# A change to a kernel

A Trainium2 kernel in Tile for eight cores. Each change is traced through the code before it is run; then its result is given, and at the end why.

## The inputs

From the reference program:

~~~python
D_MODEL = 1024
BATCH = 1
SEQ = 1024
DEPTH = 4
N_MIXERS = 3
BLOCK_Q = 128
EPS = 1e-6
GLA_HEADS = 4
GLA_KEY_DIM = D_MODEL // 2
GLA_VAL_DIM = D_MODEL
GLA_DK = GLA_KEY_DIM // GLA_HEADS
GLA_DV = GLA_VAL_DIM // GLA_HEADS
GLA_GATE_RANK = 16
GLA_GATE_NORMALIZER = 16.0
GLA_CHUNK = 64
GLA_IN = 2 * GLA_KEY_DIM + 2 * GLA_VAL_DIM + GLA_GATE_RANK
MLA_HEADS = 16
MLA_Q_RANK = 256
MLA_KV_RANK = 128
MLA_NOPE = 128
MLA_ROPE = 64
MLA_V = 128
MLA_WIDTH = MLA_HEADS * MLA_V
MLA_IN = MLA_Q_RANK + MLA_KV_RANK + MLA_ROPE + MLA_WIDTH
ROPE_THETA = 10000.0
SB_HEADS = 16
SB_HEAD_DIM = 64
SB_WIDTH = SB_HEADS * SB_HEAD_DIM
SB_IN = 4 * SB_WIDTH
N_GLA_LAYERS = (DEPTH + 2) // 3
N_MLA_LAYERS = (DEPTH + 1) // 3
N_SB_LAYERS = DEPTH // 3
kernel_name = "interleaved_gla_mla_stickbreaking_trunk"
_drawn_inputs = setup_float32
def setup_float32(seed: int = 0) -> dict:
    key = jax.random.key(0)
    ks = jax.random.split(key, 20)
    def w(k, shape, fan_in):
        return jax.random.normal(k, shape, jnp.float32) * (fan_in ** -0.5)
    def gain(k, shape):
        return 1.0 + 0.01 * jax.random.normal(k, shape, jnp.float32)
    nA, nB, nC = N_GLA_LAYERS, N_MLA_LAYERS, N_SB_LAYERS
    return {
        "x": jax.random.normal(ks[0], (BATCH, SEQ, D_MODEL), jnp.float32),
        "norm_g": gain(ks[1], (DEPTH, D_MODEL)),
        "final_g": gain(ks[2], (D_MODEL,)),
        "gla_w_in": w(ks[3], (nA, D_MODEL, GLA_IN), D_MODEL),
        "gla_w_gate2": w(ks[4], (nA, GLA_GATE_RANK, GLA_KEY_DIM), GLA_GATE_RANK),
        "gla_b_gate": 0.1 * jax.random.normal(ks[5], (nA, GLA_KEY_DIM), jnp.float32),
        "gla_norm_g": gain(ks[6], (nA, GLA_DV)),
        "gla_w_out": w(ks[7], (nA, GLA_VAL_DIM, D_MODEL), GLA_VAL_DIM),
        "mla_w_in": w(ks[8], (nB, D_MODEL, MLA_IN), D_MODEL),
        "mla_q_norm_g": gain(ks[9], (nB, MLA_Q_RANK)),
        "mla_kv_norm_g": gain(ks[10], (nB, MLA_KV_RANK)),
        "mla_w_uq": w(ks[11], (nB, MLA_Q_RANK, MLA_HEADS * (MLA_NOPE + MLA_ROPE)), MLA_Q_RANK),
        "mla_w_ukv": w(ks[12], (nB, MLA_KV_RANK, MLA_HEADS * (MLA_NOPE + MLA_V)), MLA_KV_RANK),
        "mla_w_out": w(ks[13], (nB, MLA_WIDTH, D_MODEL), MLA_WIDTH),
        "sb_w_in": w(ks[14], (nC, D_MODEL, SB_IN), D_MODEL),
        "sb_w_out": w(ks[15], (nC, SB_WIDTH, D_MODEL), SB_WIDTH),
    }
def setup_float32(seed=0):
    import zlib
    import numpy as np
    out = dict(_drawn_inputs(seed))
    spreads = {}
    factors = {'norm_g': 2.99,
     'final_g': 5.568,
     'gla_norm_g': 6.571,
     'mla_q_norm_g': 8.0,
     'mla_kv_norm_g': 8.0}
    for name, (base, spread) in spreads.items():
        noise = np.random.default_rng([zlib.crc32(name.encode()), seed]).standard_normal(out[name].shape)
        drawn = base * np.exp(spread * noise) if base else spread * noise
        out[name] = __import__('jax').numpy.asarray(drawn.astype(out[name].dtype))
    for name, factor in factors.items():
        out[name] = (out[name] * factor).astype(out[name].dtype)
    return out
def setup_inputs():
    return {k: jnp.asarray(v).astype(jnp.bfloat16) for k, v in setup_float32(0).items()}
~~~

## The kernel

This version passes the check below. Parts that the changes do not touch are left out, as marked.

~~~python
import contextlib
import numpy as np
import ml_dtypes
import concourse.bass as bass
from concourse import mybir
from concourse.libnrt import PhysicalAddress, get_dma_mask_from_physical
from concourse.replica_groups import logical_to_physical_core_id
DT = mybir.dt.bfloat16
H = mybir.dt.float16
F32 = mybir.dt.float32
AF = mybir.ActivationFunctionType
ALU = mybir.AluOpType
# ... lines 13 to 21 left out
        self.prio, self.delay, self.after, self.pen, self.kind = prio, delay, after, pen, kind
# ... lines 23 to 69 left out
def _consts():
# ... lines 71 to 79 left out
    cm = (s <= t).astype(np.float64)
# ... lines 81 to 85 left out
    packed = np.concatenate([ident, 0.5 * ident, m1, cm, mla_neg, sb_neg, ntri, nones, mend, m2], axis=1)
# ... lines 87 to 107 left out
def _build(tc, nc, ins, out, wp, ap, kp):
# ... lines 109 to 143 left out
    ident, _, m1, cm, mla_neg, sb_neg, ntri, nones, mend = (cst[:, 128 * i:128 * i + 128] for i in range(9))
# ... lines 145 to 173 left out
    def bcast_row(src, n, name):
        t = wp.tile([128, n], DT, name=name)
        small_load(out=t[:], in_=src.to_broadcast([128, n]))
        return t
    gB = [None] * 5
    def load_gain(i):
        src = ins["norm_g"][i:i + 1, :] if i < 4 else ins["final_g"][:].unsqueeze(0)
        t = wp.tile([128, 1024], DT, name="gain", tag="gain", bufs=2)
        (nc.sync.dma_start if i == 0 else wload)(out=t[:], in_=src.to_broadcast([128, 1024]))
# ... lines 183 to 319 left out
    def rstd_of(ssq, n, width, eps=EPS):
        ms = kp.tile([128, n], F32, name="ms", tag="ms", bufs=4)
        nc.vector.tensor_scalar(ms[:], ssq, 1.0 / width, eps, op0=ALU.mult, op1=ALU.add)
# ... lines 323 to 325 left out
    def warm(n):
        p = b1([128, 512])
        for i in range(n):
            nc.tensor.matmul(p[:], ident16, cst16[:], start=i == 0, stop=i == n - 1)
    class Norm:
        def __init__(self, gb, slot=None):
# ... lines 332 to 334 left out
            self.junk = kp.tile([128, 512], DT, name="junk", tag="junk", bufs=1)
# ... lines 336 to 338 left out
        def piece(self, i, add, gain=None):
            o, n = SPL[i]
            sl = slice(o, o + n)
            if gain is None:
                gain = self.gb[:, sl]
            if add is not None:
                nc.vector.tensor_tensor(out=x[:, sl], in0=x[:, sl], in1=add, op=ALU.add)
                src = x[:, sl]
            else:
                src = xb[:, sl]
            nc.scalar.activation(self.junk[:, 0:n], src, AF.Square, scale=1.0 / 512, accum_out=self.ssq[:, i:i + 1])
            nc.vector.scalar_tensor_tensor(out=self.xg[:, sl], in0=src, scalar=0.0625, in1=gain,
                                           op0=ALU.mult, op1=ALU.mult)
# ... lines 352 to 354 left out
        def tr(self, i):
# ... lines 356 to 360 left out
            if i == 0:
                nc.scalar.copy(self.raw[:, c:c + m], pt[:])
# ... lines 363 to 386 left out
        def last(self):
            self.tr(2)
            self.dg = kp.tile([128, 128], H, name="ndg", tag="dg", bufs=4)
            nc.vector.tensor_scalar(self.dg[:], ident16, self.r[:], None, op0=ALU.mult)
        def rows(self):
# ... lines 392 to 394 left out
            nc.scalar.copy(rB[:], p[:])
        def norm_T(self, *engs):
            rB = self.rB
            hT = kp.tile([128, 8, 128], H, name="hT", tag="hT")
            for c, eng in zip((0, 4), engs):
                eng.tensor_tensor(out=hT[:, c:c + 4], in0=self.raw[:, c:c + 4],
                                        in1=rB[:].unsqueeze(1).to_broadcast([128, 4, 128]), op=ALU.mult)
            return hT
    def transpose_to(dst, src, n):
        for c in range(0, n, 4):
            m = min(4, n - c)
            pt = b1([128, m, 128], H)
            for i in range(m):
                nc.tensor.transpose(pt[:, i], src[:, 128 * (c + i):128 * (c + i) + 128], ident16)
            if c % 8 == 0:
                nc.vector.tensor_copy(dst[:, c:c + m], pt[:])
            else:
                nc.scalar.copy(dst[:, c:c + m], pt[:])
    def out_proj(lhs, w, groups, gb, slot, gains=(None,) * 3):
        po = [b1([128, 512]) for _ in range(3)]
        last = groups[-1][-1]
        first = groups[0][0]
        nm = Norm(gb, slot)
        for ks in groups:
            for i, (o, n) in enumerate(SPL):
                for k in ks:
                    nc.tensor.matmul(po[i][:, 0:n], lhs(k), w(k)[:, o:o + n], start=k == first, stop=k == last)
        nm.pieces([po[i][:, 0:n] for i, (o, n) in enumerate(SPL)], gains)
        return nm
    def gla(nm, w, gb, first, slot, hook):
        alT = kp.tile([17, 128], H, name="alT", tag="alT", bufs=1)
        at = s2(14, [128, 4, 128], H)
        snd2 = s2(8, [128, 8, 128], H)
        nc.gpsimd.memset(alT[:], 1.0)
        nc.gpsimd.memset(at[64:128, :, 0:64], 0.0)
# ... lines 430 to 440 left out
        if not first:
            kmm(range(8))
        if first:
            nm.rows()
            for t, f in ((hident, 0.5), (xident, 512.0), (oident, 8.0)):
                nc.gpsimd.tensor_scalar(t, ident16, f, None, op0=ALU.mult)
# ... lines 447 to 449 left out
        if not first:
            nm.rows()
        nc.vector.tensor_tensor(out=alT[0:16], in0=pa[:], in1=nm.rB[0:16], op=ALU.mult)
        hT = nm.norm_T(nc.gpsimd, nc.vector if first else nc.gpsimd)
        pv = {}
        v = s2(3, [128, 1024], H)
        def vmm(o, n, ks, evac=True):
# ... lines 457 to 460 left out
            if ks[-1] == 7 and evac:
                nc.scalar.activation(v[:, o:o + n], pv[o][:], AF.Copy, scale=nm.r[:])
# ... lines 463 to 466 left out
        if first:
# ... lines 468 to 471 left out
        if not first:
            nc.scalar.activation(k16[:], pk[:], AF.Copy, scale=nm.r[:])
# ... lines 474 to 476 left out
        nc.scalar.activation(sp[:], pz[:], AF.Softplus, scale=-1.0)
        if first:
# ... lines 479 to 492 left out
        def em_ep(pc):
            cq = s2(0, [128, 4, 128], F32)
            em = s2(17 if first else 1, [128, 4, 128], F32)
            ep = s2(2, [128, 4, 128], F32)
            nc.vector.tensor_scalar(cq[:], pc[:], 42.0, -42.0, op0=ALU.min, op1=ALU.max)
            nc.scalar.activation(em[:], cq[:], AF.Exp, scale=-1.0)
# ... lines 499 to 505 left out
        if first:
# ... lines 507 to 513 left out
        nc.vector.scalar_tensor_tensor(out=kdec[:], in0=pk[:], scalar=nm.r[:], in1=ed[:], op0=ALU.mult, op1=ALU.mult)
        if first:
            em, ep = em_ep(pc)
            vall(range(3, 8))
            nc.scalar.activation(k16[:], pk[:], AF.Copy, scale=nm.r[:])
# ... lines 519 to 522 left out
        nc.vector.tensor_copy(
            snd[:, :, 64:65].rearrange("p (h e) o -> p h e o", e=2),
            eaux[:, :, 6:7].unsqueeze(2).to_broadcast([128, 4, 2, 1]))
        if first:
            for h in range(4):
                o = 256 * h
                src = pv[0][:, o:o + 256] if h < 2 else pv[o][:]
                if h < 2:
                    nc.scalar.activation(v[:, o:o + 256], src, AF.Copy, scale=nm.r[:])
                else:
                    nc.vector.tensor_scalar(v[:, o:o + 256], src, nm.r[:], None, op0=ALU.mult)
            parts = ((0, 1, nc.scalar.copy), (2, 1, nc.vector.tensor_copy), (1, 1, nc.scalar.copy),
                     (3, 1, nc.vector.tensor_copy))
        else:
            vmm(512, 256, range(8))
            vmm(768, 256, range(8))
            parts = ((0, 2, nc.vector.tensor_copy), (2, 1, nc.scalar.copy), (3, 1, nc.scalar.copy))
# ... lines 540 to 542 left out
        for h0, m, copy in parts:
# ... lines 544 to 547 left out
            last = copy(sndb[:, 2 * h0:2 * h0 + 2 * m, 0:128], p[:].rearrange("p h (e c) -> p (h e) c", e=2))
        if not first:
# ... lines 550 to 552 left out
        if first:
# ... lines 554 to 559 left out
        nc.vector.tensor_tensor(out=kf[:], in0=pkT[:], in1=em[:], op=ALU.mult)
        khi = s2(0, [128, 2, 4, 128])
        klo = s2(17, [128, 2, 4, 128])
        nc.scalar.copy(khi[:, 0], kf[:])
        kx = s2(12, [128, 2, 4, 64], H)
        qf = s2(1, [128, 4, 128], F32)
        nc.gpsimd.tensor_tensor(out=kx[:, 0], in0=kf[:, :, 0:64],
                                in1=eaux[:, :, 4:5].to_broadcast([128, 4, 64]), op=ALU.mult)
        nc.gpsimd.tensor_tensor(out=klo[:, 0], in0=kf[:], in1=khi[:, 0], op=ALU.subtract)
        qt = s2(15, [128, 4, 128], H)
        def q_scaled():
            nc.vector.scalar_tensor_tensor(out=qf[:], in0=pqT[:], scalar=128.0 ** -0.5, in1=ep[:],
                                           op0=ALU.mult, op1=ALU.mult)
            nc.scalar.copy(khi[:, 1], qf[:])
            if not first:
                kx_q()
                klo_q(nc.gpsimd)
            for h in range(4):
                for e in range(2):
                    sl = slice(64 * e, 64 * e + 64)
                    nc.scalar.activation(qt[:, h, sl], qf[:, h, sl], AF.Copy, scale=eaux[:, h, e:e + 1])
        def kx_q():
            nc.gpsimd.tensor_tensor(out=kx[:, 1], in0=qf[:, :, 64:128],
                                    in1=eaux[:, :, 5:6].to_broadcast([128, 4, 64]), op=ALU.mult)
        def klo_q(eng):
            eng.tensor_tensor(out=klo[:, 1], in0=qf[:], in1=khi[:, 1], op=ALU.subtract)
        if not first:
            q_scaled()
        nc.vector.tensor_copy(snd2[:, 1], rcvb[:, 0, 0:128])
        for r in range(2, 8):
            for e in range(2):
                sl = slice(64 * e, 64 * e + 64)
                nc.vector.scalar_tensor_tensor(out=snd2[:, r, sl], in0=snd2[:, r - 1, sl],
                                               scalar=rcv[:, r - 1, 64:65], in1=rcvb[:, r - 1, sl],
                                               op0=ALU.mult, op1=ALU.add)
            if r == 5 and first:
                q_scaled()
        n = cc.remote_dma_broadcast_einops(sin[:], snd2[:], remote_sem=cc.sems[1], rearrange="R p S c -> S p R c")
        cc.wait_inc(cc.sems[1], n, acquire=[sin[:]])
        coll.__exit__(None, None, None)
        if first:
            kx_q()
            klo_q(nc.vector)
        sgT = s2(4, [128, 8, 128], H)
        pgs = {}
        gates = []
        def gate(m0, n):
            for m in range(m0, m0 + n):
                c = m // 4 * 4
                if c not in pgs:
                    pgs[c] = b1([128, 4, 128])
                for k in range(8):
                    nc.tensor.matmul(pgs[c][:, m - c], w.part[3][:, k, 128 * m:128 * m + 128], hT[:, k],
                                     start=k == 0, stop=k == 7)
                if m - c == 3:
                    gate_th(c)
        def gate_k(c, ks):
            if c not in pgs:
                pgs[c] = b1([128, 4, 128])
            for k in ks:
                for m in range(4):
                    nc.tensor.matmul(pgs[c][:, m], w.part[3][:, k, 128 * (c + m):128 * (c + m) + 128], hT[:, k],
                                     start=k == 0 and m == 0, stop=k == 7 and m == 3, skip_group_check=True)
            if ks[-1] == 7:
                gate_th(c)
        def gate_th(c):
            th = s2(5, [128, 4, 128], H) if c == 0 else s2(11, [128, 4, 128], H)
            nc.scalar.activation(th[:], pgs[c][:], AF.Tanh, scale=0.5)
            gates.append((c, th, pgs[c]))
        def diag_of(i, h, rs):
            dg = kp.tile([128, 128], H, name="odg", tag="dg", bufs=4)
            if i:
                nc.scalar.activation(dg[:], oident, AF.Copy, scale=rs[:, h:h + 1])
            else:
                nc.vector.tensor_scalar(dg[:], oident, rs[:, h:h + 1], None, op0=ALU.mult)
            return dg
        def gate_ends(n):
            for _ in range(n):
                c, th, p = gates.pop(0)
                nc.vector.scalar_tensor_tensor(out=sgT[:, c:c + 4], in0=th[:], scalar=1.0, in1=p[:],
                                               op0=ALU.add, op1=ALU.mult)
        if first:
            gate_k(0, range(0, 6))
        else:
            gate(0, 6)
        pat = b1([128, 4, 128])
        for h in range(4):
            for e in range(2):
                sl = slice(64 * e, 64 * e + 64)
                trip = [(khi, khi), (klo, khi), (khi, klo)]
                for i, (ka, qa) in enumerate(trip):
# ... lines 651 to 671 stand in the diff
        gssq = kp.tile([128, 4], F32, name="gssq", tag="gssq")
        junk = kp.tile([128, 256], DT, name="gjunk", tag="gjunk", bufs=1)
        junk2 = kp.tile([128, 256], DT, name="gjunk2", tag="junk", bufs=1)
        og = s2(2, [128, 1024], H)
        ogT = kp.tile([128, 8, 128], H, name="ogT", tag="hT")
        gn = kp.tile([128, 2], F32, name="gn32", tag="gn32", bufs=1)
# ... lines 678 to 692 stand in the diff
        dgs = [diag_of(h // 2, h % 2, rs[h // 2]) for h in range(4)]
        if not first:
            warm(2)
        for b in range(2):
            pt = b1([128, 4, 128])
            for k in range(4 * b, 4 * b + 4):
# ... lines 699 to 704 stand in the diff
                                               in1=sgT[:, sl], op0=ALU.mult, op1=ALU.mult)
        gains = (None,) * 3
        if first:
            gp = [b1([128, 512]) for _ in range(2)]
# ... lines 709 to 715 stand in the diff
        pg = b1([128, 4, 128])
        for i in range(4):
            for k in range(8):
                nc.tensor.matmul(pg[:, i], wgt[:, k, 128 * (c + i):128 * (c + i) + 128], hT[:, k],
                                 start=k == 0, stop=k == 7)
        th = s2(11 + (c // 4) % 2, [128, 4, 128], H)
        nc.scalar.activation(th[:], pg[:], AF.Tanh, scale=0.5)
        def end():
            nc.vector.scalar_tensor_tensor(out=dst, in0=th[:], scalar=1.0, in1=pg[:], op0=ALU.add, op1=ALU.mult)
        return end
    def mla(nm, w):
        latT = wp.tile([128, 4, 8, 128], H, name="latT", tag="gla_w1")
        coll = tc.collective(replica_groups=G8, shared_outs=[latT[:]], sems=2)
        cc = coll.__enter__()
        lat = kp.tile([128, 512], H, name="lat", tag="s2_7", bufs=1)
        lsnd = kp.tile([128, 4, 128], H, name="lsnd", tag="s2_8", bufs=1)
        plA, plB = b1([128, 256]), b1([128, 256])
        def lmm(p, o, ks):
            for k in ks:
                nc.tensor.matmul(p[:], nm.raw[:, k], w.lat[:, k, o:o + 256], start=k == 0, stop=k == 7)
        mla_swaps(w)
        nm.last()
        lmm(plA, 256, range(8))
        nm.rows()
        lmm(plB, 0, range(8))
        warm(2)
        epx = kp.tile([128, 1], F32, name="epx", tag="epx")
        nc.vector.tensor_scalar(epx[:], nm.ms[:], EPS, None, op0=ALU.mult)
        junk = kp.tile([128, 256], DT, name="gjunk", tag="gjunk", bufs=1)
        t1 = kp.tile([128, 64], F32, name="t1", tag="t1", bufs=1)
        t2 = kp.tile([128, 64], F32, name="t2", tag="t2", bufs=1)
        ssq = kp.tile([128, 2], F32, name="lssq", tag="lssq")
        sgT = [s2(15 + i, [128, 8, 128], H) for i in range(2)]
        def lat_T(a):
            pt = b2([128, 2, 128], H)
            for i in range(2):
                o = 256 * a + 128 * i
                nc.tensor.transpose(pt[:, i], lat[:, o:o + 128], ident16)
            return nc.scalar.copy(lsnd[:, 2 * a:2 * a + 2], pt[:])
        nc.scalar.activation(junk[:, 0:128], plA[:, 0:128], AF.Square, accum_out=ssq[:, 1:2])
        nc.scalar.activation(junk[:], plB[:], AF.Square, accum_out=ssq[:, 0:1])
        rA = rstd_of(ssq[:, 1:2], 1, 128.0, epx[:])
        for t, o in ((t1, 0), (t2, 64)):
            nc.vector.scalar_tensor_tensor(out=t[:], in0=plA[:, 128 + o:192 + o], scalar=nm.r[:], in1=w.tok[:, o:o + 64],
                                           op0=ALU.mult, op1=ALU.mult)
        for i in range(2):
            nc.vector.tensor_tensor(out=lat[:, 384 + 64 * i:448 + 64 * i], in0=t1[:], in1=t2[:], op=ALU.add)
        nc.vector.scalar_tensor_tensor(out=lat[:, 256:384], in0=plA[:, 0:128], scalar=rA[:], in1=w.gkv[:],
                                       op0=ALU.mult, op1=ALU.mult)
        rB = rstd_of(ssq[:, 0:1], 1, 256.0, epx[:])
        hT = nm.norm_T(nc.vector, nc.gpsimd)
        mla_rope_cols(w)
        nc.vector.scalar_tensor_tensor(out=lat[:, 0:256], in0=plB[:], scalar=rB[:], in1=w.gq[:],
                                       op0=ALU.mult, op1=ALU.mult)
        lat_T(1)
        warm(4)
        last = lat_T(0)
        for i in (1, 0):
            n = cc.remote_dma_broadcast_einops(latT[:, 2 * i:2 * i + 2], lsnd[:, 2 * i:2 * i + 2],
                                               remote_sem=cc.sems[i], repeat="R p k t -> S p k R t")
        for i in (1, 0):
            cc.wait_inc(cc.sems[i], n, acquire=[latT[:, 2 * i:2 * i + 2]])
        coll.__exit__(None, None, None)
        cfg.behind = last
        cfg.depth = 3
        load_mla_rest(w)
        load_sb_qkv(ws)
        load_gain(3)
        lt = latT[:].rearrange("p k r t -> p k (r t)")
        qn = [s2(h, [128, 1024], H) for h in range(2)]
        kn = [s2(2 + h, [128, 1024], H) for h in range(2)]
        qr = [s2(4, [128, 1024], H), s2(17, [128, 1024], H)]
        nc.gpsimd.memset(qr[0][64:128], 0.0)
        nc.gpsimd.memset(qr[1][0:64], 0.0)
        vv = [s2(13 + i, [128, 4, 256], H) for i in range(2)]
        wv = w.ukv[:].rearrange("p (h x) -> p h x", h=2)[:, :, 128:256]
        rec, osnds = [], []
        for h in range(2):
            osnds.append(s2(9 + 2 * h, [128, 8, 128], H))
            rec.append(s2(10 + 2 * h, [128, 8, 128], H))
# ... lines 796 to 802 left out
        def copy(dst, src, scale=None):
            def fn(eng):
                if eng == "act":
                    if scale is None:
                        nc.scalar.copy(dst(), src())
                    else:
                        nc.scalar.mul(dst(), src(), scale)
                elif scale is None:
                    nc.vector.tensor_copy(dst(), src())
                else:
                    nc.vector.tensor_scalar(dst(), src(), scale, None, op0=ALU.mult)
            return fn
        def evac(n, dst, src, dep, scale=None, prio=0, engs=("act", "dve")):
            durs = {"act": 0.055 + 0.00083 * n, "dve": 0.07 + 0.00104 * n}
            o = op(copy(dst, src, scale), {e: durs[e] for e in engs}, [dep], prio=prio)
# ... lines 818 to 855 left out
        def add_rope(c, prio):
            sl = slice(512 * c, 512 * c + 512)
            ms = []
            ts = K()
            for i, (wt, off) in enumerate(((w.qr, 0), (w.qs, 1024))):
                t = K()
                o = op(mm_q(wt, 0, c, t), {"pe": 1024 * COL}, acq="b1", after=T_Q, prio=prio)
                def mul(eng, t=t, i=i, off=off):
                    d = s2((6 if c else 8) - 1 + i, [128, 512], H)
                    setattr(ts, "ab"[i], d)
                    nc.vector.tensor_tensor(out=d[:], in0=t.p[:], in1=w.tab[:, off + 512 * c:off + 512 * c + 512], op=ALU.mult)
# ... lines 867 to 869 left out
            for h in range(2):
                def add(eng, h=h):
                    hs = slice(64 * h, 64 * h + 64)
                    (nc.vector if eng == "dve" else nc.gpsimd).tensor_tensor(
                        out=qr[h][hs, sl], in0=ts.a[hs], in1=ts.b[hs], op=ALU.add)
# ... lines 875 to 891 left out
        def add_unit(u):
# ... lines 893 to 895 left out
            qs = slice(128 * i, 128 * i + 128)
# ... lines 897 to 907 left out
            def expu(eng):
                T.pe = s2(5 + u % 2, [128, 1024], H)
                T.ls = kp.tile([128, 1], F32, name="ls", tag="ls", bufs=4)
                nc.scalar.activation(T.pe[:, 0:nk], T.ps[:, 0:nk], AF.Exp, bias=T.nb[:], accum_out=T.ls[:])
            def diag(eng):
# ... lines 913 to 915 left out
                nc.vector.tensor_scalar(T.dg[:], hident, rc[:], None, op0=ALU.mult)
# ... lines 917 to 952 left out
            def pv(eng):
                T.po = b1([128, 128])
                for j in range(i + 1):
                    nc.tensor.matmul(T.po[:], vv[j // 4][:, j % 4, 128 * h:128 * h + 128], T.ptt[:, j],
                                     start=j == 0, stop=j == i)
            T.pv = op(pv, {"pe": COL * nk}, T.evs + VP, acq="b1", prio=p + 6)
            OE[h].append(evac(128, lambda: osnds[h][:, i], lambda: T.po[:], T.pv, prio=p + 7))
        for u in range(NU):
            add_unit(u)
        def gated(h):
            for i in range(2):
                nc.vector.tensor_tensor(out=rec[h][:, 4 * i:4 * i + 4], in0=rec[h][:, 4 * i:4 * i + 4],
                                        in1=sgT[i][:].rearrange("p (r h) t -> p r h t", h=2)[:, :, h], op=ALU.mult)
        def add_gate(m, after, prio):
# ... lines 967 to 972 left out
            def act(eng):
                t.th = kp.tile([128, 128], H, name="th1", tag="th1")
                nc.scalar.activation(t.th[:], t.p[:], AF.Tanh, scale=0.5)
            def end(eng):
                nc.vector.scalar_tensor_tensor(out=sgT[b][:, r], in0=t.th[:], scalar=1.0, in1=t.p[:],
                                               op0=ALU.add, op1=ALU.mult)
# ... lines 979 to 1019 left out
    def sbk(nm, w, gb):
        rk, rq, rv = s2(3, [128, 8, 128], H), s2(2, [128, 8, 128], H), s2(13, [128, 8, 128], H)
        def exchange(dst, src):
            with tc.collective(replica_groups=G8, shared_outs=[dst[:]], sems=1) as cc:
                n = cc.remote_dma_broadcast_einops(dst[:], src[:], remote_sem=cc.sems[0], rearrange="R p S t -> S p R t")
# ... lines 1025 to 1037 left out
        for c in (0, 4):
            nc.vector.tensor_tensor(out=snd[:, c:c + 4], in0=pks[c // 4][:],
                                    in1=nm.rB[:].unsqueeze(1).to_broadcast([128, 4, 128]), op=ALU.mult)
# ... lines 1041 to 1045 left out
        for c in (0, 4):
# ... lines 1047 to 1053 left out
            else:
                nc.vector.tensor_scalar(snd[:, c:c + 4], p[:], 0.125, None, op0=ALU.mult)
# ... lines 1056 to 1092 left out
        def scores(T, j, c, e, stop, accl=None):
            T.p = [b1([128, 512]) for _ in range(2)]
            for h in range(2):
                hs = slice(64 * h, 64 * h + 64)
                nc.tensor.matmul(T.p[h][:, 0:e - c], kT[hs, 128 * j:128 * j + 128], qT[hs, c:e], start=True, stop=stop)
            if accl is not None:
                lo = 128 * j
                for h in range(2):
                    hs = slice(64 * h, 64 * h + 64)
# ... lines 1102 to 1141 left out
        for j in range(7, -1, -1):
# ... lines 1143 to 1159 left out
            if j < 7:
                n = 896 - 128 * j
                for h in range(2):
                    lo_s, hi_s = slice(64 * h, 64 * h + 64), slice(64 - 64 * h, 128 - 64 * h)
# ... lines 1164 to 1180 left out
        for b in range(2):
            t = K()
            def th(eng, b=b, t=t):
                t.th = s2(11 + b, [128, 4, 128], H)
                nc.scalar.activation(t.th[:], G[b].p[:], AF.Tanh, scale=0.5)
            def end(eng, b=b, t=t):
                nc.vector.scalar_tensor_tensor(out=sgT[:, 4 * b:4 * b + 4], in0=t.th[:], scalar=1.0, in1=G[b].p[:],
                                               op0=ALU.add, op1=ALU.mult)
# ... lines 1189 to 1193 left out
        P.o, P.first = {}, {}
        pvs = []
        evs = []
        for u, (j, c, e) in enumerate(pairs):
# ... lines 1198 to 1235 left out
            if pvs[-1].acq:
                P.first[c // 512] = pvs[-1]
            if j == 0:
                b = c // 512
                def oev(eng, b=b):
                    if eng == "dve":
                        nc.vector.tensor_scalar(osnd[:, 4 * b:4 * b + 4], P.o[b][:], 0.5, None, op0=ALU.mult)
# ... lines 1243 to 1245 left out
                P.first[b].frees.append(evs[-1])
# ... lines 1247 to 1250 left out
        warm(9)
        ogT = kp.tile([128, 8, 128], H, name="sogT", tag="hT")
        for c in (0, 4):
# ... lines 1254 to 1256 left out
            nc.vector.tensor_tensor(out=ogT[:, c:c + 4], in0=pt[:], in1=sgT[:, c:c + 4], op=ALU.mult)
# ... lines 1258 to 1293 left out
    for i in range(NP):
        nc.vector.tensor_scalar(y[i][:], nm.xg[:, w * i:w * i + w], nm.r[:], None, op0=ALU.mult)
# ... lines 1296 to 1311 left out
~~~

## The check

Each version is built for the chip and then run in the instruction-level simulator with its race detector on. The run must end, and the outputs must be finite and agree with the reference within bounds. A version can fail by a data race, a semaphore race, a deadlock, NaN or inf, wrong values, a read of memory that it has not written, or a refusal by the build. The simulator fills memory that was never written with NaN and refuses most reads of bytes that still belong to an earlier tile. Tile gives a tile its slot at its first write; tiles of one tag take their slots in the order in which the code first writes them, while other ready work may be reordered; a deadlock over slots is found when the kernel is built. The race detector takes semaphore waits and drains, with what follows from them, as order. Queue order serves between TensorE's matmuls and transposes, except in the row-tile case below; on another engine it does not order a compute instruction's write after an earlier compute instruction's read, whatever the distance. It also counts as data races, when nothing orders them, two engines on one PSUM bank and 32-partition quadrant, reads included; two matmuls from different row tiles of one tiling mode into one bank and quadrant; and two Pool instructions in which different Q7 cores both read or both write the same 16 partitions, the cores being counted from each operand's start partition. A wait on an engine's compute instruction covers its earlier compute instructions. Most reads of SBUF or PSUM bytes last written under another tensor's name are refused, padding included.

## Change 1, to the kernel above

~~~diff
--- before.py
+++ after.py
@@ -651,21 +651,18 @@
                     nc.tensor.matmul(pat[sl, h, sl], ka[:, 0, h, sl], qa[:, 1, h, sl], start=i == 0, stop=i == 2)
         for h in range(4):
             nc.tensor.matmul(pat[0:64, h, 64:128], kx[:, 0, h], kx[:, 1, h], start=True, stop=True)
-        nc.scalar.copy(at[0:64, :, 64:128], pat[0:64, :, 64:128])
-        for e in range(2):
-            sl = slice(64 * e, 64 * e + 64)
-            nc.vector.tensor_tensor(out=at[sl, :, sl], in0=pat[sl, :, sl],
-                                    in1=cm[sl, sl].unsqueeze(1).to_broadcast([64, 4, 64]), op=ALU.mult)
+        nc.vector.tensor_tensor(out=at[0:64], in0=pat[0:64],
+                                in1=cm[0:64].unsqueeze(1).to_broadcast([64, 4, 128]), op=ALU.mult)
+        nc.gpsimd.tensor_tensor(out=at[64:128, :, 64:128], in0=pat[64:128, :, 64:128],
+                                in1=cm[64:128, 64:128].unsqueeze(1).to_broadcast([64, 4, 64]), op=ALU.mult)
         if first:
             gate_k(0, range(6, 8))
         else:
-            gate(6, 1)
+            gate(6, 2)
         po = [b1([128, 2, 256]) for _ in range(2)]
         for h in range(4):
             nc.tensor.matmul(po[h // 2][:, h % 2], at[:, h], v[:, 256 * h:256 * h + 256], start=h % 2 == 0, stop=False,
                              skip_group_check=True)
-        if not first:
-            gate(7, 1)
         for h in range(4):
             nc.tensor.matmul(po[h // 2][:, h % 2], qt[:, h], sin[:, 2 * h:2 * h + 2].rearrange("p a b -> p (a b)"),
                              start=False, stop=h % 2 == 1, skip_group_check=True)
@@ -678,15 +675,13 @@
         nc.vector.tensor_copy(gn[:], w.gn[:])
         gate_ends(1)
         nc.vector.tensor_scalar(og[:, 512:1024], po[1][:].rearrange("p a c -> p (a c)"), 0.0625, None, op0=ALU.mult)
-        for h in range(2):
-            nc.scalar.activation(junk[:], po[0][:, h], AF.Square, accum_out=gssq[:, h:h + 1])
+        for h in range(3):
+            nc.scalar.activation(junk[:], po[h // 2][:, h % 2], AF.Square, accum_out=gssq[:, h:h + 1])
         rs = [rstd_of(gssq[:, 0:2], 2, 256.0)]
-        for h in range(2):
-            src = og[:, 512 + 256 * h:768 + 256 * h]
-            nc.vector.scalar_tensor_tensor(out=junk2[:], in0=src, scalar=256.0, in1=src,
-                                           op0=ALU.mult, op1=ALU.mult, accum_out=gssq[:, 2 + h:3 + h])
+        nc.vector.scalar_tensor_tensor(out=junk2[:], in0=og[:, 768:1024], scalar=256.0, in1=og[:, 768:1024],
+                                       op0=ALU.mult, op1=ALU.mult, accum_out=gssq[:, 3:4])
         rs.append(rstd_of(gssq[:, 2:4], 2, 256.0))
-        nc.scalar.activation(og[:, 0:512], po[0][:].rearrange("p a c -> p (a c)"), AF.Copy, scale=0.0625)
+        nc.vector.tensor_scalar(og[:, 0:512], po[0][:].rearrange("p a c -> p (a c)"), 0.0625, None, op0=ALU.mult)
         hook()
         if first:
             gate_k(4, range(8))
@@ -699,6 +694,8 @@
                 nc.tensor.matmul(pt[:, k % 4], og[:, 128 * k:128 * k + 128], dgs[k // 2][:], start=True, stop=True)
             if b:
                 gate_ends(1)
+            elif not first:
+                warm(1)
             for e in range(2):
                 sl = slice(4 * b + e, 4 * b + e + 3, 2)
                 nc.vector.scalar_tensor_tensor(out=ogT[:, sl], in0=pt[:, e:e + 3:2], scalar=gn[:, e:e + 1],
@@ -709,7 +706,8 @@
             for c in range(2):
                 nc.tensor.matmul(gp[c][:], ones[:], g1row[:, 512 * c:512 * c + 512], start=True, stop=True)
             gains = [gp[o // 512][:, o % 512:o % 512 + n] for o, n in SPL]
-        warm(3 if first else 2)
+        if first:
+            warm(3)
         return out_proj(lambda k: ogT[:, k], lambda k: w.out[:, k],
                         [[0, 2, 1, 3, 4, 6, 5, 7]], gb, slot, gains)
     def gate_T(hT, wgt, c, dst):
~~~

### Trace

1. The diff, hunk by hunk.
 - Hunk 1a: the ScalarE copy of `pat[0:64, :, 64:128]` and two VectorE masked products (64x64 blocks) become one VectorE product over `at[0:64]` and one `nc.gpsimd.tensor_tensor` over `at[64:128, :, 64:128]`. Buffers: `at` (tag of `s2(14`), `pat` (from `b1`), `cm`.
 - Hunk 1b: for later layers `gate(6, 1)` plus a later `gate(7, 1)` becomes `gate(6, 2)` before `po`.
 - Hunk 2a: the ScalarE Square loop runs over three heads, and the VectorE square keeps only head 3. Buffers: `gssq`, `junk`, `junk2`, `po`.
 - Hunk 2b: `og[:, 0:512]` moves from ScalarE to VectorE.
 - Hunk 3: `warm(1)` is added in trip b=0 for later layers, taking one more `b1` tile.
 - Hunk 4: `warm(2)` before `out_proj` goes away for later layers; `warm(3)` stays for the first.

2. Hunk 1a, the values in the upper half. `at[0:64]` has shape [64, 4, 128], and `cm[0:64].unsqueeze(1).to_broadcast([64, 4, 128])` matches it. The mask is `(s <= t)`. For s in 0..63 and t in 64..127 it is 1 everywhere, so the product over columns 64:128 equals the old plain copy. For columns 0:64 it is the old causal block. Which matmuls fill `pat[0:64]`? With e=0, `pat[sl, h, sl]` covers rows and columns 0:64 for each h; `pat[0:64, h, 64:128]` comes from the `kx` product. All 512 columns of rows 0:64 are written before the read. Values and coverage hold.

3. Hunk 1a, the lower half. With e=1 the matmuls fill `pat[64:128, h, 64:128]` through three products (`trip`). The new instruction reads exactly those columns, and `cm[64:128, 64:128]` is the causal block, as before. Columns 0:64 of `at[64:128]` come from `nc.gpsimd.memset(at[64:128, :, 0:64], 0.0)`, which is untouched. The numbers would be the same as the old e=1 trip.

4. Hunk 1a, engine legality. The VectorE product takes one PSUM tensor input (`pat`) and the other from `cm`. `cm` is a slice of `cst`, and it is already an operand beside `pat` in the removed VectorE product, which admits at most one PSUM input, so it is in SBUF. The destination `at` is the stationary operand of a matmul, hence SBUF. That instruction is legal.
 The Pool product has `in0=pat[64:128, :, 64:128]`. In which memory is `pat`? It comes from `pat = b1([128, 4, 128])`, and it is the output of `nc.tensor.matmul(pat[sl, h, sl], ka[:, 0, h, sl], ...)`. TensorE can write only to PSUM, so `pat` must be a PSUM tile whatever the unprinted body of `b1` says. Its default of 4-byte elements gives 4 * 128 * 4 = 2048 bytes per partition, one bank.
 So a GpSimd instruction has a PSUM source. The Trainium skill's PSUM page says that GpSimd has no read or write port to PSUM, and that a GpSimd op with a PSUM operand fails the compiler back end's verifier.

5. Is there a line that closes this? A staging copy of `pat` into SBUF would do it, but no copy stands between the matmuls and the new instruction. Automatic engine choice would avoid Pool for PSUM operands, but the code names `nc.gpsimd` explicitly, so no engine is being chosen. Other Pool products in `gla` that are printed can be compared: `kx` reads `kf` or `qf`, and `eaux`; `klo` reads `kf` or `qf`, and `khi`; `norm_T` reads `self.raw` and `rB`. `kf` and `qf` are `s2` tiles written by VectorE out of `pkT` and `pqT`, which only VectorE reads. None of the printed Pool operands there is a matmul output. The new line is the exception. It is emitted without any test of `first`, so each `gla` layer contains it: depth 4 gives (4 + 2) // 3 = 2 such layers. The suspicion stands.

6. Hunk 1b. `gate(6, 2)` runs m = 6 and m = 7. For both, c = 4, and `pgs[4]` was already taken at m = 4 inside `gate(0, 6)`, so no new `b1` tile is needed. At m = 7, m - c = 3, so `gate_th(4)` appends to `gates` once, as before, only earlier than `po`. `gates` then holds c = 0 and c = 4 for the two `gate_ends(1)` calls. The tile for `th` is `s2(11, ...)`, and its first write merely moves ahead of the `po` matmuls. No count changes.

7. Hunk 2a. Trips: h=0 reads `po[0][:, 0]`, h=1 `po[0][:, 1]`, h=2 `po[1][:, 0]`, which accumulate into `gssq` columns 0, 1 and 2. Column 3 comes from `og[:, 768:1024]` on VectorE, the same 256 columns that the old h=1 trip read.
 Does the scale agree? The `og` value is `po` times 0.0625, its square carries 1/256, and `scalar=256.0` restores it; ScalarE's Square of raw `po` carries none. So column 2 has the old magnitude.
 `po[1]` is now read by ScalarE for h=2 and by VectorE for `og[:, 512:1024]`, one bank and all quadrants. Tile orders any same-bank pair of two engines within a tensor, so that pair closes. `rs` pieces read columns 0:2 and 2:4 after their writers in the code, with Tile making the waits.

8. Hunk 2b. VectorE reads one PSUM input, [128, 512], and writes fp16 to SBUF `og[:, 0:512]`. The factor 0.0625 is unchanged. `og` is read later by the `dgs` matmuls as the stationary operand for k = 0..3, after the write. Legal.

9. Hunks 3 and 4. `warm(1)` takes `p = b1(...)`, and its single matmul has i = 0, start and stop both true. It writes its own tile, and no one reads it. The slot count of `b1` is on a line left out, so the exact rotation cannot be formed. In the printed code the new tile has no reader to hold it, and it depends only on constants. Removing `warm(2)` drops one such tile and takes no data or wait with it. No fault shows here.

10. Weighing. The one fault found is certain on every schedule and comes before any run: `nc.gpsimd.tensor_tensor(out=at[64:128, :, 64:128], in0=pat[64:128, :, 64:128], ...)` gives GpSimd a PSUM operand. The remaining hunks keep values, coverage and order. The forecast is that the build refuses the kernel at that instruction.

Verdict before the run: the build refuses it (chance of passing: 3 in 100).

### Result

The version was refused by the build.

~~~text
ValueError: I-497 (InstTensorTensor): ins[0], tensor 'b1_467', is in PSUM, which the Pool engine (nc.gpsimd) cannot read or write, and the compiler refuses it. Issue this instruction on nc.vector or nc.scalar, or give it a tensor in SBUF
~~~

## Trying a fix

Step 4 found this fault: the refused InstTensorTensor is the `nc.gpsimd.tensor_tensor` over `at[64:128, :, 64:128]`, and ins[0], tensor 'b1_467', is `pat`. The repair puts that product on an engine with a PSUM port; VectorE ran the same block before. No other printed Pool line reads PSUM.

~~~diff
--- before.py
+++ after.py
@@ -654,5 +654,5 @@
         nc.vector.tensor_tensor(out=at[0:64], in0=pat[0:64],
                                 in1=cm[0:64].unsqueeze(1).to_broadcast([64, 4, 128]), op=ALU.mult)
-        nc.gpsimd.tensor_tensor(out=at[64:128, :, 64:128], in0=pat[64:128, :, 64:128],
+        nc.vector.tensor_tensor(out=at[64:128, :, 64:128], in0=pat[64:128, :, 64:128],
                                 in1=cm[64:128, 64:128].unsqueeze(1).to_broadcast([64, 4, 64]), op=ALU.mult)
         if first:
~~~

The lower block becomes the removed e=1 product, with one PSUM input on VectorE and `cm` in the same partitions, so the refusal goes. Both products now share one engine and write disjoint parts of `at`. No tile is added. The remaining risk is in what the refusal hid: the extra `b1` tile of `warm(1)` taken while `pt` is live, and the earlier `gate_th(4)`. Both look harmless, so a pass is likely. Chance of passing: 88 in 100.

The patched version passed the check.

The pass confirms that the Pool operand caused the refusal and that the rest of the change holds together in the simulator; no hunk was tested alone, and the patched version was not run on a chip. The patch cures the fault: the product that was refused no longer runs on Pool. It gives up the move of the lower block to Pool.

## Why change 1 failed

A Pool instruction may have no operand in PSUM, as the Trainium skill's PSUM page states. Before the change the lower block was formed by VectorE, in the e=1 trip of the removed loop, and VectorE may take one PSUM tensor input; that engine choice protected these lines.

On a chip. The build refuses this version, so no program exists and nothing reaches a chip.

The trace in hindsight. The forecast was right, by the right cause. Steps 4 and 5 decided it, and both hold: step 4 derived the memory of `pat` from its writer, and step 5 looked for a staging copy and for automatic engine choice and found neither.

Step 9 could not form the `b1` rotation because its slot count is left out. The patched version keeps `warm(1)`, `gate(6, 2)`, the `gssq` regrouping and the `og` move, so its pass settles those doubts together as far as the simulator goes. The trace named no second fault, and the run showed none.

To carry over. When a change moves an instruction to `nc.gpsimd`, find the memory of each operand, the output included: Pool can neither read nor write PSUM. Where the allocation is not printed, the writer can tell: a tile that a matmul writes is in PSUM.
